# A change to a kernel

A Trainium2 kernel in Tile. Each change is traced through the code before it is run; then its result is given, and at the end why.

## The inputs

From the reference program:

~~~python
D_MODEL = 1024
BATCH = 1
SEQ = 2048
DEPTH = 1
GRID_W = 64
CTX_LEN = 256
D_RWKV = 512
D_CONV = 512
RWKV_HEAD = 64
RWKV_HEADS = D_RWKV // RWKV_HEAD
CONV_WIDTH = 3
LORA_W = 64
LORA_A = 64
LORA_G = 128
N_EXPERTS = 16
EC_CAPACITY = 2
D_EXPERT = 1024
NORM_EPS = 1e-6
GN_EPS = 64e-5
RWKV_COLS = 3 * D_RWKV + LORA_W + LORA_A + LORA_G
CONV_COLS = 3 * D_CONV
D_IN = RWKV_COLS + CONV_COLS
kernel_name = "hybrid_rwkv7_shortconv_ecmoe_dit_block"
_drawn_inputs = setup_inputs
def setup_inputs(seed: int = 0) -> dict:
    key = jax.random.key(seed)
    ks = jax.random.split(key, 28)
    L = DEPTH
    nrm = lambda k, shape, scale: jax.random.normal(k, shape, jnp.float32) * scale
    return {
        'x': nrm(ks[0], (BATCH, SEQ, D_MODEL), 1.0),
        'c': nrm(ks[1], (BATCH, D_MODEL), 1.0),
        'ctx': nrm(ks[2], (BATCH, CTX_LEN, D_MODEL), 1.0),
        'c_ctx': nrm(ks[3], (D_MODEL,), 1.0),
        'ada_w': nrm(ks[4], (L, D_MODEL, 6 * D_MODEL), 0.5 * D_MODEL ** -0.5),
        'ada_b': nrm(ks[5], (L, 6 * D_MODEL), 0.02),
        'norm1_g': 1.0 + nrm(ks[6], (L, D_MODEL), 0.02),
        'norm2_g': 1.0 + nrm(ks[7], (L, D_MODEL), 0.02),
        'w_in': nrm(ks[8], (L, D_MODEL, D_IN), D_MODEL ** -0.5),
        'shift_mu': jax.random.uniform(ks[9], (L, RWKV_COLS), jnp.float32),
        'w0': jax.random.uniform(ks[10], (L, 2, D_RWKV), jnp.float32, minval=-6.0, maxval=1.0),
        'w_lora_up': nrm(ks[11], (L, 2, LORA_W, D_RWKV), 0.1 * LORA_W ** -0.5),
        'a0': nrm(ks[12], (L, 2, D_RWKV), 0.5),
        'a_lora_up': nrm(ks[13], (L, 2, LORA_A, D_RWKV), LORA_A ** -0.5),
        'k_k': 0.85 + nrm(ks[14], (L, D_RWKV), 0.05),
        'k_a': 1.0 + nrm(ks[15], (L, D_RWKV), 0.05),
        'r_k': nrm(ks[16], (L, RWKV_HEADS, RWKV_HEAD), 0.1),
        'g_lora_up': nrm(ks[17], (L, LORA_G, D_RWKV), LORA_G ** -0.5),
        'gn_g': 1.0 + nrm(ks[18], (L, D_RWKV), 0.02),
        'gn_b': nrm(ks[19], (L, D_RWKV), 0.02),
        'conv_w': nrm(ks[20], (L, CONV_WIDTH, D_CONV), CONV_WIDTH ** -0.5),
        'w_out': nrm(ks[21], (L, D_RWKV + D_CONV, D_MODEL), (D_RWKV + D_CONV) ** -0.5),
        'router_w': nrm(ks[22], (L, D_MODEL, N_EXPERTS), D_MODEL ** -0.5),
        'exp_w_gate': nrm(ks[23], (L, N_EXPERTS, D_MODEL, D_EXPERT), D_MODEL ** -0.5),
        'exp_w_up': nrm(ks[24], (L, N_EXPERTS, D_MODEL, D_EXPERT), D_MODEL ** -0.5),
        'exp_w_down': nrm(ks[25], (L, N_EXPERTS, D_EXPERT, D_MODEL), D_EXPERT ** -0.5),
        'final_g': 1.0 + nrm(ks[26], (D_MODEL,), 0.02),
    }
def setup_inputs(seed=0):
    import zlib
    import numpy as np
    out = dict(_drawn_inputs(seed))
    spreads = {}
    factors = {'ctx': 23.193,
     'c_ctx': 36.049,
     'norm1_g': 5.161,
     'norm2_g': 29.875,
     'w_lora_up': 64.0,
     'a0': 2.826,
     'k_k': 48.224,
     'k_a': 5.524,
     'gn_g': 200.0,
     'gn_b': 200.0,
     'final_g': 21.856,
     'w0': 3.101}
    for name, (base, spread) in spreads.items():
        noise = np.random.default_rng([zlib.crc32(name.encode()), seed]).standard_normal(out[name].shape)
        drawn = base * np.exp(spread * noise) if base else spread * noise
        out[name] = __import__('jax').numpy.asarray(drawn.astype(out[name].dtype))
    for name, factor in factors.items():
        out[name] = (out[name] * factor).astype(out[name].dtype)
    return out
~~~

## The kernel

This version passes the check below. Parts that the changes do not touch are left out, as marked.

~~~python
from contextlib import ExitStack
import concourse.bass as bass
import concourse.tile as tile
from concourse import mybir
from concourse._compat import with_exitstack
F32 = mybir.dt.float32
F32R = mybir.dt.float32r
BF = mybir.dt.bfloat16
I32 = mybir.dt.int32
AF = mybir.ActivationFunctionType
OP = mybir.AluOpType
AX = mybir.AxisListType
# ... lines 13 to 16 left out
KT = 8
# ... lines 18 to 20 left out
H = 8
HP = 4
C = 64
NCC = TC // C
NCL = T // C
# ... lines 26 to 33 left out
def _dap(t, off, ap):
    a = t[tuple(slice(None) for _ in t.shape)] if not isinstance(t, bass.AP) else t
    return bass.AP(tensor=a.tensor, offset=a.offset + off, ap=ap)
def consts(ctx, tc, k, I):
    nc = tc.nc
    p = ctx.enter_context(tc.tile_pool(name="consts", bufs=1))
# ... lines 40 to 42 left out
    k.ident = p.tile([128, 128], F32, name="ident")
    nc.vector.tensor_scalar(k.ident, jp, 0.0, None, op0=OP.is_equal)
# ... lines 45 to 64 left out
def split(k, nc, H_, L_, src, heng, leng=None):
    if heng == "act":
        nc.scalar.copy(H_, src)
    elif heng == "pool":
        nc.gpsimd.tensor_copy(H_, src)
    else:
        nc.vector.tensor_copy(H_, src)
    (leng or nc.vector).tensor_tensor(L_, src, H_.bitcast(F32), op=OP.subtract)
def ada_first(ctx, tc, k, I, pool, psum, RH, RL):
# ... lines 74 to 80 left out
    rows = []
    for q in range(4):
        r = k.bp.tile([2, 512], F32, name="adarow", tag="ev", bufs=5)
        nc.scalar.dma_start(r, _dap(I["adab_a"], q * 512, [[0, 2], [1, 512]]))
        rows.append(r)
    nrt = pool.tile([128, 2, 2048], F32, name="adaw2", tag="nrb", bufs=1)
    w = [(RH if i % 2 else RL)([128, 2048], F32, "adaw") for i in range(6)] + [nrt[:, 0], nrt[:, 1]]
    for i in range(KT):
        (nc.sync if i % 2 else nc.scalar).dma_start(w[i], I["ada_a"][i])
    ps = [psum.tile([2, 512], F32, name=f"adp{q}", tag=("pw", "acc")[q // 2], bufs=2) for q in range(4)]
    for kt in range(KT):
        for q in range(4):
# ... lines 93 to 99 stand in the diff
    n1 = k.cv[:, n0:n0 + 8]
    nc.vector.tensor_copy(k.modB, pt[:, 0:8])
    nc.vector.scalar_tensor_tensor(k.modA, pt[:, 8:16], 1.0, n1.unsqueeze(2).to_broadcast([128, 8, 2]), op0=OP.add,
                                   op1=OP.mult)
def ada_gen(tc, k, I, S):
    nc = tc.nc
# ... lines 106 to 108 left out
    for part in range(8):
        acc = bp.tile([128, 512], F32, name="adacc", tag="ev", bufs=5)
        for kt in range(0, KT, 2):
            w = bp.tile([128, 2, 512], F32, name="adaw2", tag="xt", bufs=2)
            nc.sync.dma_start(w, I["ada_b"][part, kt:kt + 2].rearrange("k p n -> p k n"))
            for q in range(2):
                if kt + q == 0:
                    nc.scalar.activation(acc, w[:, q], AF.Copy, scale=k.sc[:, 0, 0:1])
                else:
                    nc.scalar.activation(w[:, q], w[:, q], AF.Copy, scale=k.sc[:, kt + q, 0:1])
                    nc.gpsimd.tensor_tensor(acc, acc, w[:, q], op=OP.add)
        ps = k.bps.tile([128, 512], F32, name="pj")
        if part < 4:
            for b in range(4):
                nc.tensor.matmul(ps[:, b:b + 1], acc[:, b * 128:b * 128 + 128], k.ones[:, 0:1], start=True, stop=True)
            bb = k.cv[:, b0 + 4 * part:b0 + 4 * part + 4]
            cs = slice(4 * (part % 2), 4 * (part % 2) + 4)
            if part < 2:
# ... lines 127 to 132 left out
        else:
            r = bp.tile([1, 512], F32, name="adar", tag="ev", bufs=5)
            nc.sync.dma_start(r, I["ada_rows"][part // 2 - 2:part // 2 - 1, (part % 2) * 512:(part % 2) * 512 + 512])
            nc.tensor.matmul(ps[0:1], k.ones[:, 0:1], acc, start=True, stop=True)
            nc.vector.tensor_tensor(r, ps[0:1], r, op=OP.add)
            nc.sync.dma_start(S["GR"][part // 2 - 2:part // 2 - 1, (part % 2) * 512:(part % 2) * 512 + 512], r)
        yield
class Rot:
    def __init__(self, srcs):
        self.srcs = srcs
        self.n = 0
    def __call__(self, shape, dt, name):
        p, tag, bufs = self.srcs[self.n % len(self.srcs)]
        self.n += 1
# ... lines 147 to 153 stand in the diff
    for half in range(2):
        w = k.bp.tile([128, KT // 2, 128], F32, name="wr", bufs=2)
        nc.sync.dma_start(w, I["w_in"][b][:, half * KT // 2:(half + 1) * KT // 2])
        wH = k.bp.tile([128, KT // 2, 128], F32R, name="wH", bufs=3)
        wL = k.bp.tile([128, KT // 2, 128], F32R, name="wL", bufs=3)
        split(k, nc, wH, wL, w, "act")
        hs.append((wH, wL))
    return hs
def block_mm(nc, ws, tiles, outs):
    for (hH, hL), ps in zip(tiles, outs):
        m = 0
        for kt in range(KT):
            wH, wL = ws[kt // (KT // 2)]
            kw = kt % (KT // 2)
            for wa, ha in ((wH, hH), (wH, hL), (wL, hH)):
                nc.tensor.matmul(ps, wa[:, kw, :], ha[:, kt, :], start=m == 0, stop=m == 3 * KT - 1)
                m += 1
def proj_phase(ctx_, tc, k, I, S):
    nc = tc.nc
    bp = k.bp
    with ExitStack() as ctx:
        pool = ctx.enter_context(tc.tile_pool(name="pj", bufs=2))
        psum = ctx.enter_context(tc.tile_pool(name="pjps", bufs=2, space=bass.MemoryType.PSUM))
# ... lines 177 to 179 left out
        ada_first(ctx, tc, k, I, pool, psum, RH, RL)
# ... lines 181 to 196 left out
        hsel = pool.tile([128, H], F32, name="hsel", bufs=1)
# ... lines 198 to 201 left out
        nc.vector.tensor_scalar(hsel, jp[:, 0:H], pf, None, op0=OP.is_equal)
# ... lines 203 to 206 left out
        for q, nm in enumerate(("wup2", "aup2")):
            upr = pool.tile([128, 2, 512], F32, name="upr", tag="kd", bufs=2)
            nc.scalar.dma_start(upr, I[nm])
            nc.scalar.copy(upH[:, q], upr)
            rows = slice(64 * q, 64 * q + 64)
            nc.vector.tensor_tensor(upL[rows], upr[rows], upH[rows, q].bitcast(F32), op=OP.subtract)
# ... lines 213 to 216 left out
        split(k, nc, gupH, gupL, gupr, "act")
        halo = pool.tile([128, 14, 2, PR], F32, name="halo", bufs=1)
        gn = pool.tile([128, 2, 512], F32, name="gn", bufs=1)
        nc.scalar.dma_start(gn, _dap(I["gnrows"], 0, [[0, 128], [512, 2], [1, 512]]))
        def prep_tile(src, r0, which, spill):
            xs = []
            for j in range(2):
# ... lines 224 to 229 left out
                nc.vector.tensor_scalar(m, ss, 1.0 / D, EPS, op0=OP.mult, op1=OP.add)
                s = pool.tile([128, 1], F32, name="sss", bufs=4)
                nc.scalar.activation(s, m, AF.Sqrt)
                r = pool.tile([128, 1], F32, name="ssr", bufs=4)
                nc.vector.reciprocal(r, s)
                nc.vector.tensor_scalar(x, x, r, None, op0=OP.mult)
# ... lines 236 to 242 stand in the diff
                        nc.tensor.transpose(pt[:, q, j * 128:j * 128 + 128], xs[j][:, kt * 128:kt * 128 + 128], k.ident)
                h = bp.tile([128, 2, 256], F32, name="htmp", tag="ev", bufs=5)
                for q in range(2):
                    kt = 2 * k2 + q
                    nc.scalar.activation(h[:, q], pt[:, q], AF.Identity, scale=k.modA[:, kt, which:which + 1],
                                         bias=k.modB[:, kt, which:which + 1])
                ks = slice(2 * k2, 2 * k2 + 2)
                split(k, nc, hH[:, ks], hL[:, ks], h, "dve")
                if spill:
                    nc.sync.dma_start(_dap(S["HS"], 2 * k2 * 128 * T + r0, [[T, 128], [128 * T, 2], [1, 256]]), h)
            return hH, hL
        r64 = lambda z: z.rearrange("p (r w) -> p r w", w=W_ROW)
        def to_heads(t, j, mult, t0, n):
            w = mult * NTOK
            return _dap(t, j * 16 * w + mult * t0, [[64 * w, H], [w, 16], [1, mult * n]])
        def evac_lat(b, p, ps):
# ... lines 259 to 268 left out
            nc.scalar.copy(e[:, 2:10, 0:W_ROW], ps.rearrange("p (r w) -> p r w", w=W_ROW))
# ... lines 270 to 272 left out
        def evac_ctx(ps):
# ... lines 274 to 276 left out
            nc.scalar.copy(e[:, 1:1 + TC], ps)
            return e
        SH = (-1, 1, -PR, PR)
        def mixed(b, u, e, q):
            t0, n, i0 = u
            nr = n // W_ROW
            segs = [(slice(0, 128), (b - 1 if b < 9 else b - 10) % 4)] if b not in (0, 9) else [(slice(32 * g, 32 * g + 32), g) for g in range(4)]
            if t0 < TC:
                base = r64(e[:, 1:1 + TC])
                view = lambda rows, g: r64(e[rows, (0 if g % 2 == 0 else 2):(0 if g % 2 == 0 else 2) + TC])
            else:
                base = e[:, i0:i0 + nr, 0:W_ROW]
                ef = e.rearrange("p r w -> p (r w)")
                def view(rows, g):
                    if g >= 2:
                        d = 1 if g == 3 else -1
                        return e[rows, i0 + d:i0 + d + nr, 0:W_ROW]
                    o = i0 * PR + SH[g]
                    if g == 1:
                        return e[rows, i0:i0 + nr, 1:1 + W_ROW]
                    return ef[rows, o:o + nr * PR].rearrange("p (r w) -> p r w", w=PR)[:, :, 0:W_ROW]
            nc.scalar.activation(q, base, AF.Copy, scale=omu[:, b:b + 1])
            for rows, g in segs:
                nc.vector.scalar_tensor_tensor(q[rows], view(rows, g), k.cv[rows, mu0 + b:mu0 + b + 1], q[rows],
# ... lines 301 to 303 left out
        def post_wa(units, es):
# ... lines 305 to 307 left out
            for u, e in zip(units, es):
                t0, n, _ = u
# ... lines 310 to 313 left out
                for z in range(2):
                    nc.sync.dma_start(q[64 * z:64 * z + 64, :n],
                                      _dap(S["WA"], 16 * z * NTOK + t0, [[32 * NTOK, 4], [NTOK, 16], [1, n]]))
                cs = slice(t0 - n0, t0 - n0 + n)
                nc.scalar.activation(q[0:64, :n], q[0:64, :n], AF.Tanh)
                split(k, nc, xw[0:64, cs], xw[64:128, cs], q[0:64, :n], "dve")
                split(k, nc, xa[64:128, cs], xa[0:64, cs], q[64:128, :n], "dve")
            xwa["w"], xwa["a"], xwa["o"] = xw, xa, n0
        def post_k(j, units, es):
            for iu, (u, e) in enumerate(zip(units, es)):
                t0, n, _ = u
# ... lines 325 to 334 left out
                ps = psum.tile([128, 512], F32, name="acc")
                for i in range(4):
                    sq = pool.tile([128, 512], F32, name="sq", tag="sg", bufs=2)
                    nc.scalar.activation(sq[:, :n], kq[:, i, :n], AF.Square, scale=cvs(k, "kk", i))
# ... lines 339 to 347 left out
        def post_r(j, units, es):
            for u, e in zip(units, es):
                t0, n, _ = u
# ... lines 351 to 357 left out
        def post_kd(j, units):
            for u in units:
                t0, n, _ = u
# ... lines 361 to 364 left out
                for d in range(2):
                    ch = slice(j * 128, j * 128 + 128)
                    bk = pool.tile([128, 8, 2, C], F32, name="bk", tag="kd", bufs=2)
                    zs = []
                    for z, xx in enumerate((xwa["w"], xwa["a"])):
                        rows = slice(64 * z, 64 * z + 64)
                        pw = psum.tile([128, 512], F32, name="pw")
                        nc.tensor.matmul(pw[:, :n], upH[:, z, d, ch], xx[:, o:o + n], start=True, stop=False)
                        nc.tensor.matmul(pw[:, :n], upL[rows, d, ch], xx[rows, o:o + n], start=False, stop=True)
                        zs.append(pw[:, :n])
# ... lines 375 to 380 left out
                    kd, kb = bk[:, :nb, 1], bk[:, :nb, 0, ::-1] if d else bk[:, :nb, 0]
# ... lines 382 to 386 left out
                    nc.sync.dma_start(to_heads(S["KBD"][d], j, 2, t0, n), bk[:, :nb].rearrange("p c x t -> p (c x t)"))
                    bks.append(bk)
                if t0 < TC:
                    continue
                t = pool.tile([128, 8, C], F32, name="bt", tag="q", bufs=2)
# ... lines 392 to 394 left out
                if j == 0:
                    st["b", t0] = psum.tile([128, 4, H], F32, name="acc")
# ... lines 397 to 402 left out
                if j == 3:
                    st["o", t0] = pool.tile([128, 4, H], F32, name="bo")
# ... lines 405 to 407 left out
        def post_v(j, units, es):
            for u, e in zip(units, es):
                t0, n, _ = u
# ... lines 411 to 417 left out
                for a in range(0, n, 128):
                    m = min(128, n - a)
                    ps = psum.tile([128, 4, H, 16], F32, name="pw")
                    for i in range(4):
                        nc.tensor.transpose(ps[:m, i].rearrange("p h c -> p (h c)"), vq[:, i, a:a + m], k.ident)
                    v = pool.tile([128, H, 4, 16], F32, name="vt", tag="sg", bufs=2)
                    nc.scalar.copy(v[:m].rearrange("p h g c -> p g h c"), ps[:m])
                    vf = v.rearrange("p h g c -> p (h g c)")
                    nc.sync.dma_start(S["V"][t0 + a:t0 + a + m, :], vf[:m])
# ... lines 427 to 429 left out
                    nc.gpsimd.tensor_tensor(w[:m].rearrange("p (h c) -> p h c", c=C), v[:m].rearrange("p h g c -> p h (g c)"),
                                            st["o", t0][:m, a // 128].unsqueeze(2).to_broadcast([m, H, C]), op=OP.mult)
# ... lines 432 to 434 left out
        def post_g(units, es):
            for u, e in zip(units, es):
                t0, n, _ = u
# ... lines 438 to 444 left out
                split(k, nc, gH[:, :n], gL[:, :n], q[:, :n], "dve")
                for a in range(0, n, 128):
                    m = min(128, n - a)
                    ps = psum.tile([128, 512], F32, name="pw")
# ... lines 449 to 454 left out
                    nc.scalar.copy(st["g", t0][:m, a // 128], ps[:m])
# ... lines 456 to 459 left out
        for p in range(4):
            tiles = []
            if p == 0:
                tiles.append(prep_tile(I["ctx"], 0, 1, False))
            for q in range(2):
                tiles.append(prep_tile(I["x"], p * 512 + q * 256, 0, True))
            if p == 0:
                units = [(0, TC, 0), (TC, 448, 2)]
            elif p < 3:
                units = [(TC + p * 512 - 64, 512, 1)]
            else:
# ... lines 471 to 477 stand in the diff
                    block_mm(nc, ws, tiles[:1], [pc[:, :TC]])
                    es.append(evac_ctx(pc[:, :TC]))
                elif p == 0:
                    es.append(None)
                block_mm(nc, ws, tiles[-2:], [ps[:, 0:256], ps[:, 256:512]])
                e = evac_lat(b, p, ps)
                es += [e] * (len(units) - len(es))
                while queue:
                    queue.pop(0)()
                if b == 0:
                    queue.append(lambda u=units, z=es: post_wa(u, z))
                elif b < 5:
                    queue.append(lambda u=units, z=es, j=b - 1: post_k(j, u, z))
                elif b < 9:
                    queue.append(lambda u=units, z=es, j=b - 5: post_r(j, u, z))
                    queue.append(lambda u=units, j=b - 5: post_kd(j, u))
                elif b == 9:
                    queue.append(lambda u=units, z=es: post_g(u, z))
                else:
                    queue.append(lambda u=units, z=es, j=b - 10: post_v(j, u, z))
        for f in queue:
            f()
def conv_gen(tc, k, I, S):
# ... lines 501 to 504 left out
    for p in range(4):
        tiles = []
        for q in range(2):
            hH = bp.tile([128, KT, 256], F32R, name="hH", tag="hH", bufs=2)
            hL = bp.tile([128, KT, 256], F32R, name="hL", tag="hL", bufs=2)
            for half in range(2):
                r = bp.tile([128, KT // 2, 256], F32, name="hr", tag="xt", bufs=2)
                nc.sync.dma_start(r, _dap(S["HS"], half * KT // 2 * 128 * T + p * 512 + q * 256,
                                          [[T, 128], [128 * T, KT // 2], [1, 256]]))
                ks = slice(half * KT // 2, (half + 1) * KT // 2)
                split(k, nc, hH[:, ks], hL[:, ks], r, "act")
            tiles.append((hH, hL))
        yield
        last = p == 3
        for j in range(4):
            pss = []
            cu = bp.tile([128, 515], F32, name="cu", tag="ev", bufs=5)
            b1 = bp.tile([128, 515], F32, name="cb", tag="ev", bufs=5)
            for part in range(3):
                ws = load_block(tc, k, I, 14 + 3 * j + part)
                ps = k.bps.tile([128, 512], F32, name="pj")
                block_mm(nc, ws, tiles, [ps[:, 0:256], ps[:, 256:512]])
                if part == 0:
                    nc.scalar.copy(cu[:, 2:514], ps)
                elif part == 1:
                    nc.gpsimd.tensor_copy(cu[:, 0:2], hal[:, j, 0:2])
                    nc.vector.tensor_tensor(cu[:, 2:514], ps, cu[:, 2:514], op=OP.mult)
                    if last:
                        nc.gpsimd.memset(cu[:, 514:515], 0.0)
                    else:
                        nc.gpsimd.tensor_copy(hal[:, j, 0:2], cu[:, 512:514])
                else:
                    nc.gpsimd.tensor_copy(b1[:, 0:1], hal[:, j, 2:3])
                    nc.scalar.copy(b1[:, 1:513], ps)
# ... lines 539 to 542 left out
                    nc.scalar.activation(t[:, :n], cu[:, 0:n], AF.Copy, scale=cvs(k, "cw", j))
# ... lines 544 to 547 left out
                    lo = 1 if p == 0 else 0
                    o = p * 512 - 1 + lo
                    nc.sync.dma_start(S["CV"][j][:, o:o + n - lo], t[:, lo:n])
                yield
def wkv_phase(ctx_, tc, k, I, S, fill):
    nc = tc.nc
    with ExitStack() as ctx:
        sb = ctx.enter_context(tc.tile_pool(name="wkv", bufs=2))
        st = ctx.enter_context(tc.tile_pool(name="wst", bufs=1))
        psum = ctx.enter_context(tc.tile_pool(name="wps", bufs=1, space=bass.MemoryType.PSUM))
        masks = []
        for d in range(2):
            mask = st.tile([128, 128], F32, name=f"mask{d}")
            nc.gpsimd.memset(mask, 1.0)
            for half in range(2):
                for ar in range(2):
                    ss = -1 if half == 0 or d == 0 else 1
                    ts = 1 if ar == 0 or d == 0 else -1
                    v = mask[64 * half:64 * half + 64, 64 * ar:64 * ar + 64]
                    nc.gpsimd.affine_select(v, v, pattern=[[ts, 64]], compare_op=OP.is_ge if ar else OP.is_gt, fill=0.0,
                                            base=-63 * (ss + ts) // 2, channel_multiplier=ss)
            masks.append(mask)
        Sb = [[st.tile([128, HP, 128], F32, name=f"Sb{d}{q}") for q in range(2)] for d in range(2)]
        for d in range(2):
            for q in range(2):
                nc.gpsimd.memset(Sb[d][q], 0.0)
        order = [[(True, c) for c in range(NCC)] + [(False, c) for c in range(NCL)],
# ... lines 575 to 580 stand in the diff
        def prep(s, d):
            isctx, c = order[d][s]
            c0 = c if d == 0 else c - 1
            t0 = tok0(isctx, c0)
            n = 2 * C
            ct = sb.tile([128, HP, n], F32, name="inc", bufs=2)
            nc.sync.dma_start(ct, _dap(S["C_"][d], t0, [[NTOK, 128], [128 * NTOK, HP], [1, n]]))
            bk = sb.tile([128, HP, 2, 2, C], F32, name="bk", bufs=6)
            ar = sb.tile([128, HP, 2, 2, C], F32, name="ar", bufs=6)
            nr = ar if d == 0 else sb.tile([128, HP, 2, 2, C], F32, name="nr", bufs=1)
            for t, src in ((bk, S["KBD"][d]), (nr, S["NR"])):
                nc.sync.dma_start(t.rearrange("p h c x t -> p h (c x t)"),
                                  _dap(src, 2 * t0, [[2 * NTOK, 128], [256 * NTOK, HP], [1, 2 * n]]))
            cv = lambda t: t.rearrange("p h (c t) -> p (h c) t", t=C)
            em = sb.tile([128, HP * 2, C + 1], F32, name="em", bufs=1)
            ep = sb.tile([128, HP * 2, C + 1], F32, name="ep", bufs=1)
            nc.gpsimd.memset(em[:, :, 0:1], 1.0)
            nc.gpsimd.memset(ep[:, :, 0:1], 1.0)
            nc.scalar.activation(em[:, :, 1:], cv(ct), AF.Exp, scale=-LAM)
            nc.scalar.activation(ep[:, :, 1:], cv(ct), AF.Exp, scale=LAM)
            pc = sb.tile([128, HP * 2], F32, name="pc", bufs=9)
            nc.gpsimd.tensor_copy(pc, em[:, :, C])
            if d == 0:
                fa, fr, fb = em[:, :, 0:C], em[:, :, 1:], ep[:, :, 1:]
            else:
                fa, fr, fb = ep[:, :, 1:], ep[:, :, 0:C], em[:, :, 0:C]
            xv = lambda t, x: t.rearrange("p h c x t -> p (h c) x t")[:, :, x]
            rev = lambda v: v[:, :, ::-1] if d else v
            for t, i0, i1, e in ((xv(ar, 0), rev(xv(nr, 0)), rev(fa), nc.vector), (xv(bk, 0), xv(bk, 0), rev(fb), nc.vector),
                                 (xv(bk, 1), xv(bk, 1), fb, nc.vector), (xv(ar, 1), xv(nr, 1), fr, nc.gpsimd)):
                e.tensor_tensor(t, i0, i1, op=OP.mult)
            fl = lambda t, q: t.rearrange("p h c x t -> p h c (x t)")[:, :, q]
# ... lines 613 to 639 stand in the diff
            nc.scalar.copy(bt, pt)
            slots[s, d][2] = bt
            uv = sb.tile([128, H, C], F32, name="uv", bufs=4)
            nc.sync.dma_start(uv[64:128], _dap(S["V"], tok0(isctx, c) * 512, [[512, 64], [64, H], [1, 64]]))
            slots[s, d][3] = uv
        def solve(n):
            ti, to = S["TI"][n], S["TO"][n]
            x = sb.tile([128, 32, 32], F32, name="x", bufs=1)
            X = sb.tile([128, 16, 32], F32, name="X", bufs=1)
            nc.sync.dma_start(x, _dap(ti, 0, [[0, 2], [1024, 64], [1, 1024]]))
            for par in range(2):
                nc.sync.dma_start(X[64 * par:64 * par + 64], _dap(ti, 32 * par, [[1024, 64], [64, 16], [1, 32]]))
            for t in range(1, 31):
                r = (t + 1) // 2
                m = 31 - t
                tmp = sb.tile([128, 128], F32, name="tmp")
                tv = tmp[:, :r * m].rearrange("p (a b) -> p a b", b=m)
                nc.vector.tensor_tensor(tv, X[:, 0:r, t:t + 1].to_broadcast([128, r, m]),
                                        x[:, t:t + 1, t + 1:].to_broadcast([128, r, m]), op=OP.mult)
                nc.vector.tensor_tensor(X[:, 0:r, t + 1:], X[:, 0:r, t + 1:], tv, op=OP.add)
            xf = X.rearrange("p a b -> p (a b)")
            for par in range(2):
# ... lines 662 to 687 stand in the diff
                isctx, c = order[d][s]
                ar, g, bt, uv, pc = slots.pop((s, d))
                so, sn = Sb[d][s % 2], Sb[d][(s + 1) % 2]
                wy = psum.tile([128, H, C], F32, name=f"wy{d}")
                for p in range(HP):
# ... lines 693 to 699 stand in the diff
                st_.append((isctx, c, ar, g, bt, uv, pc, so, sn, wy, w))
            for d in range(2):
# ... lines 702 to 708 stand in the diff
                if s < NS - 1:
                    sp = psum.tile([128, HP, C], F32, name="ps", tag="pu", bufs=2)
                    for h in range(H):
                        r = slice(64 * (h % 2), 64 * (h % 2) + 64)
                        nc.tensor.matmul(sp[r, h // 2], bt[:, h // 2, r], uv[:, h], start=True, stop=True)
                    f = pc if d == 0 else slots[s + 1, d][4]
                    sc = sb.tile([128, HP, C], F32, name="sc", bufs=4)
                    if s == 0:
                        nc.vector.tensor_copy(sc, sp)
                    else:
                        nc.vector.tensor_tensor(sc, sp, Sc[d], op=OP.add)
                    for par in range(2):
                        r = slice(64 * par, 64 * par + 64)
                        nc.vector.tensor_tensor(sn[r, :, 64 * par:64 * par + 64], sc[r],
                                                f[r].unsqueeze(2).to_broadcast([64, HP, C]), op=OP.mult)
                    nc.gpsimd.tensor_tensor(sc, sc, f.unsqueeze(2).to_broadcast([128, HP, C]), op=OP.mult)
                    Sc[d] = sc
            for d in range(2):
# ... lines 727 to 733 stand in the diff
                                      w[64:128].rearrange("p h t -> p (h t)"))
        Sc = [None, None]
        NG = NS // 2
        def look(s):
            if s % 2:
# ... lines 739 to 754 stand in the diff
        look(-3)
        solve(0)
        fill(2)
        look(-1)
        for s in range(NS):
            chain(s)
            look(s)
            fill(75 // 20 + 1 if s < 20 else 100, s >= 20)
        fill(0, True)
        fill(0, True)
def first_half(tc, k, I, S):
    with ExitStack() as ctx:
        shared_pools(ctx, tc, k)
        proj_phase(ctx, tc, k, I, S)
        fill = filler(tc, k, I, S)
        wkv_phase(ctx, tc, k, I, S, fill)
OUT_ORDER = [z for i in range(8) for z in (7 - i, 8 + i)]
def load_wo(tc, k, I, S, half):
# ... lines 773 to 775 left out
    for n in range(2):
        g = bp.tile([128, 512], F32, name="g1row", tag="wr", bufs=2)
        nc.sync.dma_start(g, _dap(S["GR"], 512 * n, [[0, 128], [1, 512]]))
        gr.append(g)
    res = []
    for kt in range(4):
        if kt % 2 == 0:
            H_ = bp.tile([128, 2, D], F32R, name="woH", tag="hH", bufs=2)
            L_ = bp.tile([128, 2, D], F32R, name="woL", tag="hL", bufs=2)
        w = bp.tile([128, D], F32, name="wo", tag="xt", bufs=2)
        nc.sync.dma_start(w, I["w_out"][4 * half + kt])
        for n in range(2):
            cs = slice(512 * n, 512 * n + 512)
            nc.vector.tensor_tensor(w[:, cs], w[:, cs], gr[n], op=OP.mult)
        split(k, nc, H_[:, kt % 2], L_[:, kt % 2], w, "act")
        res.append((H_[:, kt % 2], L_[:, kt % 2]))
    return res
def wo_mm(nc, ps, aH, aL, wo, n):
    cs = slice(n * 512, n * 512 + 512)
    m = 0
    for kt in range(4):
        wH, wL = wo[kt]
        for a, b in ((aH, wH), (aH, wL), (aL, wH)):
            nc.tensor.matmul(ps, a[:, kt], b[:, cs], start=m == 0, stop=m == 11)
            m += 1
def conv_out_gen(tc, k, I, S):
# ... lines 802 to 805 left out
    for i in OUT_ORDER:
# ... lines 807 to 810 left out
        nc.sync.dma_start(cv, _dap(S["CV_"], r0, [[T, 128], [128 * T, 4], [1, 128]]))
        aH = bp.tile([128, 4, 128], F32R, name="caH", tag="wH", bufs=3)
        aL = bp.tile([128, 4, 128], F32R, name="caL", tag="wL", bufs=3)
        split(k, nc, aH, aL, cv, "act")
        for n in range(2):
            ps = k.bps.tile([128, 512], F32, name="pj")
            wo_mm(nc, ps, aH, aL, wo, n)
            cs = slice(n * 512, n * 512 + 512)
# ... lines 819 to 821 left out
def out_gen(tc, k, I, S):
# ... lines 823 to 830 left out
    nc.vector.tensor_tensor(rb, rt, k.mod2B.unsqueeze(2).to_broadcast([128, KT, NE]), op=OP.mult)
    nc.vector.tensor_tensor(rt, rt, k.mod2A.unsqueeze(2).to_broadcast([128, KT, NE]), op=OP.mult)
    pb = k.bps.tile([128, 512], F32, name="pj")
# ... lines 834 to 837 left out
    for i in OUT_ORDER:
        yield
        r0 = i * 128
        y, y1, gg, vb = (bp.tile([128, H, C], F32, name=nm, tag="ev", bufs=5) for nm in ("oy", "oy1", "ogg", "ovb"))
# ... lines 842 to 849 left out
        mean = sm("omean", H)
        nc.vector.tensor_reduce(mean, y, AX.X, OP.add)
        nc.vector.tensor_scalar(mean, mean, 1.0 / C, None, op0=OP.mult)
        nc.vector.tensor_tensor(y, y, mean.unsqueeze(2).to_broadcast([128, H, C]), op=OP.subtract)
        nc.scalar.activation(y1, y, AF.Square)
        vr = sm("ovr", H)
        nc.vector.tensor_reduce(vr, y1, AX.X, OP.add)
        nc.vector.tensor_scalar(vr, vr, 1.0 / C, GN_EPS, op0=OP.mult, op1=OP.add)
        rs = sm("ors", H)
        nc.scalar.activation(rs, vr, AF.Sqrt)
        nc.vector.reciprocal(rs, rs)
        nc.vector.tensor_tensor(y, y, rs.unsqueeze(2).to_broadcast([128, H, C]), op=OP.mult)
        nc.gpsimd.tensor_tensor(y, y, gg, op=OP.mult)
        nc.vector.tensor_tensor(y, y, vb, op=OP.add)
        pt = k.bps.tile([128, 4, 128], F32, name="pT", tag="pj")
        for q in range(4):
            nc.tensor.transpose(pt[:, q], fl(y)[:, q * 128:q * 128 + 128], k.ident)
        aH = bp.tile([128, 4, 128], F32R, name="oaH", tag="wH", bufs=3)
        aL = bp.tile([128, 4, 128], F32R, name="oaL", tag="wL", bufs=3)
        split(k, nc, aH, aL, pt, "act")
        for n in range(2):
            ps = k.bps.tile([128, 512], F32, name="pj")
            wo_mm(nc, ps, aH, aL, wo, n)
            cs = slice(n * 512, n * 512 + 512)
            nc.vector.tensor_tensor(x[:, cs], ps, x[:, cs], op=OP.add)
        nc.sync.dma_start(S["ACC"][r0:r0 + 128, :], x)
        junk = bp.tile([128, D], BF, name="ojunk", tag="wL", bufs=3)
# ... lines 877 to 883 left out
        for hh in range(2):
            pt = k.bps.tile([128, 4, 128], F32, name="pT", tag="pj")
            for q in range(4):
                kt = 4 * hh + q
                nc.tensor.transpose(pt[:, q], x[:, kt * 128:kt * 128 + 128], k.ident)
            z = bp.tile([128, 4, 128], F32, name="oxt", tag="wH", bufs=3)
            nc.scalar.copy(z, pt)
            xt.append(z)
        pl = k.bps.tile([128, 512], F32, name="pj")
# ... lines 893 to 895 left out
        for n in range(2):
            xn = bp.tile([128, 512], F32, name="oxn", tag="wr", bufs=2)
            nc.scalar.activation(xn, x[:, 512 * n:512 * n + 512], AF.Copy, scale=r2)
            nc.sync.dma_start(S["XN"][r0:r0 + 128, 512 * n:512 * n + 512], xn)
def weave(a, b, n):
    for i, _ in enumerate(a):
# ... lines 902 to 905 left out
def filler(tc, k, I, S):
    todo = [weave(conv_gen(tc, k, I, S), ada_gen(tc, k, I, S), 6), conv_out_gen(tc, k, I, S)]
    last = [out_gen(tc, k, I, S)]
    def fill(n, out=False):
        while n > 0 and todo:
            try:
                next(todo[0])
                n -= 1
            except StopIteration:
                todo.pop(0)
        if out and last:
            try:
                next(last[0])
            except StopIteration:
                last.pop()
    return fill
def late_consts(ctx, tc, k):
    p = ctx.enter_context(tc.tile_pool(name="late", bufs=1))
    k.aff = p.tile([128, 2, NE, 8], F32, name="aff")
    k.pos = p.tile([128, 2, 128], F32, name="pos")
def gate_phase(ctx_, tc, k, I, S):
    nc = tc.nc
    with ExitStack() as ctx:
        st = ctx.enter_context(tc.tile_pool(name="ost", bufs=1))
# ... lines 930 to 933 left out
        nc.vector.tensor_tensor(lg, lg, mx.unsqueeze(2).to_broadcast([128, nt, NE]), op=OP.subtract)
# ... lines 935 to 938 left out
        nc.vector.tensor_tensor(k.aff.rearrange("p b e s -> p s b e"), lg.rearrange("p (s b) e -> p s b e", b=2),
                                rc.rearrange("p (s b) -> p s b", b=2).unsqueeze(3).to_broadcast([128, 8, 2, NE]),
                                op=OP.mult)
def topk_phase(ctx_, tc, k, I, S):
    nc = tc.nc
    with ExitStack() as ctx:
        sb = ctx.enter_context(tc.tile_pool(name="tk", bufs=2))
        st = ctx.enter_context(tc.tile_pool(name="tks", bufs=1))
        psum = ctx.enter_context(tc.tile_pool(name="tkps", bufs=2, space=bass.MemoryType.PSUM))
# ... lines 948 to 959 left out
        nc.gpsimd.affine_select(t8, b8, pattern=[[1, 128]], compare_op=OP.is_gt, fill=0.0, base=0,
                                channel_multiplier=-1)
        A = st.tile([128, 256], F32, name="A")
        pa = psum.tile([128, 2, 128], F32, name="pa", bufs=1)
        for b in range(2):
            nc.tensor.transpose(pa[:, b], k.aff[:, b].rearrange("p e s -> p (e s)"), k.ident)
# ... lines 966 to 970 left out
        def count(th, op):
# ... lines 972 to 974 left out
            ps = psum.tile([128, 1], F32, name="pc")
# ... lines 976 to 986 left out
        ps = count(tf, OP.is_gt)
# ... lines 988 to 992 left out
            pp = psum.tile([128, 1], F32, name="pc")
# ... lines 994 to 1010 left out
def moe_phase(ctx_, tc, k, I, S, out):
    nc = tc.nc
    with ExitStack() as ctx:
        sb = ctx.enter_context(tc.tile_pool(name="m", bufs=2))
        st = ctx.enter_context(tc.tile_pool(name="ms", bufs=1))
        psum = ctx.enter_context(tc.tile_pool(name="mps", bufs=2, space=bass.MemoryType.PSUM))
# ... lines 1017 to 1020 left out
        slots = st.tile([128, 256], BF, name="slots")
# ... lines 1022 to 1063 left out
        def wpiece(src):
            w = sb.tile([128, 1024], F32, name="wr", bufs=4)
            nc.sync.dma_start(w, src)
            wH = sb.tile([128, 1024], F32R, name="wH", bufs=5)
            wL = sb.tile([128, 1024], F32R, name="wL", bufs=5)
            split(k, nc, wH, wL, w, "act")
            return wH, wL
        def expert(e):
# ... lines 1072 to 1074 left out
            for k2 in range(KT // 2):
                pt = psum.tile([128, 2, 256], F32, name="pT")
# ... lines 1077 to 1088 left out
            for f in range(FB):
                pp = []
                for nm in ("w_gate", "w_up"):
                    wH, wL = wpiece(I[nm][e, f])
                    ps = psum.tile([128, 256], F32, name="pg")
                    i = 0
                    for kt in range(KT):
                        ws = slice(kt * 128, kt * 128 + 128)
# ... lines 1097 to 1108 left out
            for f in range(FB):
                wH, wL = wpiece(I["w_down"][e, f])
# ... lines 1111 to 1148 left out
    S = scratch(lambda n, s, dt: dp.tile(s, dt, name=n))
# ... lines 1150 to 1156 left out
    S = {"V": mk("V", [NTOK, 512], F32), "GG": mk("GG", [T, 512], F32), "VB": mk("VB", [T, 512], F32), "WA": mk("WA", [128, NTOK], F32),
         "HS": mk("HS", [KT, 128, T], F32), "CV_": mk("CV", [4, 128, T], F32)}
# ... lines 1159 to 1164 left out
        S[nm] = [mk(f"{nm}{n}", [64, 1024], F32) for n in range((NCC + NCL) // 2)]
# ... lines 1166 to 1171 left out
def layout(inputs):
# ... lines 1173 to 1176 left out
    pm = lambda n: np.concatenate([perm64 + 64 * i for i in range(n // 64)])
# ... lines 1178 to 1244 left out
~~~

## The check

Each version is built for the chip and then run in the instruction-level simulator with its race detector on. The run must end, and the outputs must be finite and agree with the reference within bounds. A version can fail by a data race, a semaphore race, a deadlock, NaN or inf, wrong values, a read of memory that it has not written, or a refusal by the build. The simulator fills memory that was never written with NaN and refuses most reads of bytes that still belong to an earlier tile. Tile gives a tile its slot at its first write; tiles of one tag take their slots in the order in which the code first writes them, while other ready work may be reordered; a deadlock over slots is found when the kernel is built.

## Change 1, to the kernel above

~~~diff
--- before.py
+++ after.py
@@ -93,7 +93,7 @@
             nc.tensor.matmul(ps[q], k.sc[:, kt], w[kt][:, q * 512:q * 512 + 512], start=kt == 0, stop=kt == KT - 1)
     for q in range(4):
         nc.vector.tensor_tensor(rows[q], ps[q], rows[q], op=OP.add)
-    pt = psum.tile([128, 16, 2], F32, name="adt", tag="pt", bufs=2)
+    pt = psum.tile([128, 16, 2], F32, name="adt", tag="pt", bufs=1)
     for b in range(16):
         nc.tensor.transpose(pt[:, b], rows[b // 4][:, b % 4 * 128:b % 4 * 128 + 128], k.ident[0:2, 0:2])
     n0 = COLV["n1"][0]
@@ -147,7 +147,7 @@
         return p.tile(shape, dt, name=name, tag=tag, bufs=bufs)
 def shared_pools(ctx, tc, k):
     k.bp = ctx.enter_context(tc.tile_pool(name="sh", bufs=2))
-    k.bps = ctx.enter_context(tc.tile_pool(name="shps", bufs=2, space=bass.MemoryType.PSUM))
+    k.bps = ctx.enter_context(tc.tile_pool(name="shps", bufs=1, space=bass.MemoryType.PSUM))
 def load_block(tc, k, I, b):
     nc = tc.nc
     hs = []
@@ -236,7 +236,7 @@
                 xs.append(x)
             hH, hL = RH([128, KT, 256], F32R, "hH"), RL([128, KT, 256], F32R, "hL")
             for k2 in range(KT // 2):
-                pt = psum.tile([128, 2, 256], F32, name="pt")
+                pt = psum.tile([128, 2, 256], F32, name="pt", bufs=1)
                 for q in range(2):
                     kt = 2 * k2 + q
                     for j in range(2):
@@ -471,7 +471,7 @@
                 units = [(TC + p * 512 - 64, 320, 1), (TC + p * 512 + 256, 256, 6)]
             for b in range(14):
                 ws = load_block(tc, k, I, b)
-                ps = k.bps.tile([128, 512], F32, name="pj")
+                ps = psum.tile([128, 512], F32, name="pj")
                 es = []
                 if p == 0 and not 5 <= b <= 9:
                     pc = psum.tile([128, 512], F32, name="pw")
@@ -575,6 +575,7 @@
                  [(True, c) for c in reversed(range(NCC))] + [(False, c) for c in reversed(range(NCL))]]
         NS = NCC + NCL
         slots = {}
+        hx = lambda h: h % 2 * HP + h // 2
         pre = {}
         def tok0(isctx, c):
             return c * C if isctx else TC + c * C
@@ -613,27 +614,27 @@
             for q in range(2):
                 ss = s + q if d == 0 else s + 1 - q
                 pre[ss, d] = (fl(ar, q), fl(bk, q), pc.rearrange("p (h c) -> p h c", c=2)[:, :, q])
-        def front(s, d):
-            isctx, c = order[d][s]
-            ar, bk, pc = pre.pop((s, d))
-            g = sb.tile([128, 2, HP, 2 * C], F32, name="g", bufs=8)
-            for par in range(2):
-                pg = psum.tile([128, HP, 2 * C], F32, name="pg")
-                rows = slice(64 * par, 64 * par + 64)
-                for p in range(HP):
-                    nc.tensor.matmul(pg[:, p], bk[rows, p], ar[rows, p], start=True, stop=True)
-                nc.vector.tensor_tensor(g[:, par], pg, masks[d][:, None, :].to_broadcast([128, HP, 2 * C]), op=OP.mult)
-            slots[s, d] = [ar, g, bk, None, pc]
-            lane = (d * 2 + s % 2) * 16
+        def front(s):
+            g = sb.tile([128, 2, 2, HP, 2 * C], F32, name="g", bufs=4)
+            for d in range(2):
+                ar, bk, pc = pre.pop((s, d))
+                for par in range(2):
+                    pg = psum.tile([128, HP, 2 * C], F32, name="pg", bufs=2)
+                    rows = slice(64 * par, 64 * par + 64)
+                    for p in range(HP):
+                        nc.tensor.matmul(pg[:, p], bk[rows, p], ar[rows, p], start=True, stop=True)
+                    nc.vector.tensor_tensor(g[:, d, par], pg, masks[d][:, None, :].to_broadcast([128, HP, 2 * C]),
+                                            op=OP.mult)
+                slots[s, d] = [ar, g.rearrange("p d a b c -> p d (a b) c"), bk, None, pc]
             ti = S["TI"][s // 2]
+            gf = g.rearrange("p d a b c -> p (d a b) c")
             for b in range(2):
                 rows = slice(32 * b, 32 * b + 32)
-                nc.sync.dma_start(_dap(ti, (lane + 8 * b) * 1024, [[32, 32], [1024, 8], [1, 32]]),
-                                  g[rows, :, :, 32 * b:32 * b + 32].rearrange("p a b c -> p (a b) c"))
+                nc.sync.dma_start(_dap(ti, (32 * b + 16 * (s % 2)) * 1024, [[32, 32], [1024, 16], [1, 32]]), gf[rows, :, rows])
         def tokmaj(s, d):
             isctx, c = order[d][s]
             bk = slots[s, d][2]
-            pt = psum.tile([128, HP, 128], F32, name="pbt", tag="pm")
+            pt = psum.tile([128, HP, 128], F32, name="pbt", tag="pg", bufs=2)
             for p in range(HP):
                 nc.tensor.transpose(pt[:, p, :], bk[:, p], k.ident)
             bt = sb.tile([128, HP, 128], F32, name="bt", bufs=4)
@@ -662,26 +663,24 @@
                 nc.gpsimd.memset(xf[64 * par:64 * par + 64, par:512:34], 1.0)
             for par in range(2):
                 nc.sync.dma_start(_dap(to, 32 * par, [[1024, 64], [64, 16], [1, 32]]), X[64 * par:64 * par + 64])
-        def merge(s, d):
-            ar, g, bt, uv, pc = slots[s, d]
+        def merge(s):
+            g = slots[s, 0][1].rearrange("p d h c -> p (d h) c")
             to = S["TO"][s // 2]
-            lane = (d * 2 + s % 2) * 16
             for b in range(2):
                 rows = slice(32 * b, 32 * b + 32)
-                nc.sync.dma_start(g[rows, :, :, rows].rearrange("p a b c -> p (a b) c"),
-                                  _dap(to, (lane + 8 * b) * 1024, [[32, 32], [1024, 8], [1, 32]]))
+                nc.sync.dma_start(g[rows, :, rows], _dap(to, (32 * b + 16 * (s % 2)) * 1024,
+                                                         [[32, 32], [1024, 16], [1, 32]]))
             lo, hi = slice(0, 32), slice(32, 64)
-            tn = sb.tile([32, 8, 32], F32, name="tn")
-            nc.vector.transpose(tn, g[lo, :, :, lo].rearrange("p a b c -> p (a b) c"))
-            pm = psum.tile([64, 8, 32], F32, name="pm")
-            z = sb.tile([64, 8, 32], F32, name="z")
-            for h in range(8):
-                nc.tensor.matmul(pm[hi, h], g[lo, h // 4, h % 4, hi], tn[:, h], start=True, stop=True)
-            nc.scalar.copy(z[hi], pm[hi])
-            pm2 = psum.tile([64, 8, 32], F32, name="pm")
-            for h in range(8):
-                nc.tensor.matmul(pm2[lo, h], z[hi, h], g[hi, h // 4, h % 4, hi], start=True, stop=True)
-            nc.scalar.copy(g[lo, :, :, hi].rearrange("p a b c -> p (a b) c"), pm2[lo])
+            tz = sb.tile([64, 16, 32], F32, name="tz", bufs=2)
+            nc.vector.transpose(tz[lo], g[lo, :, lo])
+            pm = psum.tile([64, 16, 32], F32, name="pm")
+            for h in range(16):
+                nc.tensor.matmul(pm[hi, h], g[lo, h, hi], tz[lo, h], start=True, stop=True)
+            nc.scalar.copy(tz[hi], pm[hi])
+            pm2 = psum.tile([64, 16, 32], F32, name="pm")
+            for h in range(16):
+                nc.tensor.matmul(pm2[lo, h], tz[hi, h], g[hi, h, hi], start=True, stop=True)
+            nc.scalar.copy(g[lo, :, hi], pm2[lo])
         def chain(s):
             st_ = []
             for d in range(2):
@@ -693,7 +692,7 @@
                     nc.tensor.matmul(wy[:, 2 * p:2 * p + 2], ar[:, p], so[:, p], start=p == 0, stop=False,
                                      skip_group_check=True)
                 for h in range(H):
-                    nc.tensor.matmul(wy[0:64, h], g[64:128, h % 2, h // 2, 0:64], uv[64:128, h], start=False, stop=True,
+                    nc.tensor.matmul(wy[0:64, h], g[64:128, d, hx(h), 0:64], uv[64:128, h], start=False, stop=True,
                                      skip_group_check=True)
                 w = sb.tile([128, H, C], F32, name="w")
                 nc.scalar.copy(w[0:64], wy[0:64])
@@ -702,7 +701,7 @@
                 isctx, c, ar, g, bt, uv, pc, so, sn, wy, w = st_[d]
                 pu = psum.tile([64, H, C], F32, name="pu", bufs=2)
                 for h in range(H):
-                    nc.tensor.matmul(pu[:, h], g[0:64, h % 2, h // 2, 0:64], w[0:64, h], start=True, stop=True)
+                    nc.tensor.matmul(pu[:, h], g[0:64, d, hx(h), 0:64], w[0:64, h], start=True, stop=True)
                 nc.scalar.copy(uv[0:64], pu)
             for d in range(2):
                 isctx, c, ar, g, bt, uv, pc, so, sn, wy, w = st_[d]
@@ -727,7 +726,7 @@
                 isctx, c, ar, g, bt, uv, pc, so, sn, wy, w = st_[d]
                 if not isctx:
                     for h in range(H):
-                        nc.tensor.matmul(wy[64:128, h], g[:, h % 2, h // 2, 64:128], uv[:, h], start=False, stop=True,
+                        nc.tensor.matmul(wy[64:128, h], g[:, d, hx(h), 64:128], uv[:, h], start=False, stop=True,
                                          skip_group_check=True)
                     nc.scalar.copy(w[64:128], wy[64:128])
                     nc.sync.dma_start(_dap(S["Y"][d], c * C * 512, [[512, 64], [1, 512]]),
@@ -739,16 +738,15 @@
                 n = (s + 3) // 2
                 if n < NG:
                     for q in range(2):
-                        for d in range(2):
-                            front(2 * n + q, d)
+                        front(2 * n + q)
                 if n + 1 < NG:
                     for d in range(2):
                         prep(2 * n + 2, d)
             elif s // 2 + 1 < NG:
                 solve(s // 2 + 1)
             if 0 <= s + 1 < NS:
+                merge(s + 1)
                 for d in range(2):
-                    merge(s + 1, d)
                     tokmaj(s + 1, d)
         for d in range(2):
             prep(0, d)
~~~

### Trace

1. Hunks in order.
- `ada_first`: `adt`, tag `pt` in `pjps`, bufs 2 to 1.
- `shared_pools`: `shps` (tag `pj`) bufs 2 to 1.
- `prep_tile`: `pt` bufs 1.
- Block loop: `ps` moves from `k.bps` to `pjps`, new tag `pj`, 2 slots.
- `hx(h) = h % 2 * HP + h // 2` added.
- `front` takes both directions: `g` is [128,2,2,4,128] with bufs 4, `pg` bufs 2, new TI lanes, and `slots` holds `g.rearrange("p d a b c -> p d (a b) c")`.
- `tokmaj`: `pbt` moves from tag `pm` to tag `pg`.
- `merge` takes both directions: `tz` replaces `tn` and `z`, `pm` is [64,16,32], new TO lanes.
- `chain`: three `g` operands become `g[rows, d, hx(h), cols]`.
- `look`: one `front` and one `merge` per step.

2. PSUM banks. The Trainium skill, page "PSUM — Partial Sum Buffer", gives 8 banks of 2 KiB per partition. In `proj_phase`, `pjps` holds pt 1 + pw 2 + acc 2 + pj 2 = 7 banks, and `shps` adds 1, giving 8. In `wkv_phase`: wy0 1, wy1 1, pu 2, pg 2, pm 1 (16×32×4 = 2048 B), shps 1, again 8. `pbt` is 4×128×4 = 2048 B, equal to `pg`. Both phases fit exactly.

3. Does one `pt` slot block? `adt` is read by the writes of `k.modB` and `k.modA` and is then free. In `prep_tile`, each `pt` is read by its two activations, which need `modA` and an `ev` slot, not a later `pt`. The trips k2 = 0..3 serialise and finish.

4. Does one `shps` slot block? In `conv_gen`, part 0's `ps` is read by `nc.scalar.copy(cu[:, 2:514], ps)`, part 1's by the multiply, and part 2's by the copy into `b1`, each before the next allocation in code. In `out_gen`, `pt` is consumed by `split(k, nc, aH, aL, pt, "act")` before `wo_mm` writes `ps`, and `z` copies out each `pT` before `pl`. The readers of `pb` and `pl` are in left-out lines. `ada_gen` reads `ps` before its `yield` in the printed branch. No printed pair of `pj` tiles is live at once.

5. Lanes of TI and TO. The new lane is 32b + 16(s%2) + (d·8 + a·4 + p), 16 lanes per DMA. s=0: b=0 covers lanes 0–15, b=1 covers 32–47. s=1: lanes 16–31 and 48–63. All 64 rows of the [64,1024] tensor are written once before `solve`, whose highest offset is 63·1024 + 1023. `solve` treats each lane alike, and `merge` reads with the same expression. `gf[rows, :, rows]` is [32,16,32], matching `[[32,32],[1024,16],[1,32]]`. The regrouping `(d h)` on the stored view has d stride 1024 and h stride 128 with 8 heads, so 1024 = 8×128 and it merges cleanly.

6. Head index. `hx(0)=0`, `hx(1)=4`, `hx(2)=1`, `hx(7)=7`. Index a·4+b with a = h%2 and b = h//2 is the old `g[.., h % 2, h // 2]`, now under `d`. `front` writes `g[:, d, par]` for all four (d, par) before the TI DMAs read it.

7. `g` slots. One tile is 2·2·4·128·4 = 8192 B, four slots give 32 KiB, the same as 8 × 4096 B. `look(-3)` writes g0 and g1, `look(-1)` writes g2 and g3, `chain(0)` and `chain(1)` release g0 and g1, then `look(1)` writes g4 and g5. In a middle trip, `look(9)` writes g12 and g13 while g10 and g11 are live and g8, g9 are released. The last `front` comes at n = NG−1. At most four tiles are live.

8. Tag `pg` shared by `pg` and `pbt`. Each `pg` is read by its mask multiply into `g`, and each `pbt` by `nc.scalar.copy(bt, pt)`. In `look(1)` the order is eight `pg` tiles, then `pbt` for (2,0) and (2,1). The multiplies need g4, freed by `chain(0)`, which precedes them in code. `bt` has 4 slots and `chain` pops two per step. No wait points forward in code order. Row tiles `par` 0 and 1 write separate live `pg` tiles, so they use separate banks.

9. `merge` operands. `nc.vector.transpose(tz[lo], g[lo, :, lo])` works on 16 blocks of 32×32 in partitions 0–31. The first matmul takes `g[lo, h, hi]` and `tz[lo, h]`, both starting at partition 0, and writes `pm[hi]`. The second takes `tz[hi, h]` and `g[hi, h, hi]`, both starting at partition 32. `tz[hi]` is written by `nc.scalar.copy(tz[hi], pm[hi])` for all 16 heads before that read. `pm2` waits for the one `pm` slot, which the same copy frees. Every matmul has `start=True, stop=True`, so each overwrites its own 32 columns. `tz` takes 2048 B × 2 = 4096 B, against 1024 B × 2 for each of `tn` and `z`: no growth.

10. Order change in `look`. `merge(s+1)` runs once before both `tokmaj`. It reads only `slots[s,0][1]`, set in `front`, and `tokmaj` touches index 2 and 3. `merge(1)` in `look(0)` reads TO[0], written by `solve(0)`. `merge(2)` in `look(1)` reads TO[1], written by `solve(1)` in `look(0)`. Removed: the separate `pm` slot waits between `pbt` and `pm`; the data dependencies on `bk` and `bt` remain tracked per tile.

11. Are PSUM bits disturbed? `wy{d}` keeps its own bank through its open group, and the new `start=True` matmuls land in `pm` and `pg` banks. The `wy` group is opened by `start=p == 0`, unchanged.

12. Weighing. The bank counts are 8 of 8 in both phases, the lane maps agree between `front` and `merge`, and `hx` reproduces the old indexing. The riskiest new access is the `merge` DMA into `g[rows, :, rows]` from TO, which matches `front` through the shared offset `(32 * b + 16 * (s % 2)) * 1024`. The remaining risk is a slot cycle through the single `pj` bank in lines left out. The forecast is a pass.

Verdict before the run: it passes the check (chance of passing: 77 in 100).

### Result

The version passed the check.

## Why change 1 passed

A near version failed with a data race:

~~~text
PsumBankConflict: PSUM bank conflict (core 0): PE WRITE(pg_6779) and the earlier PE WRITE(pg_6779) both use PSUM bank 1, partitions 0-31, and nothing orders them: the earlier instruction is PE instruction #3704 and engine PE is only synchronized with PE instructions through #3699. PSUM collision: two Tensor Engine matmuls from different row tiles (stationary operands at SBUF partitions 0 and 64, tiling mode 64x128) write the same PSUM bank quadrant (partitions 0-127 and 0-127) without ordering. The PE array runs different row tiles of one tiling mode concurrently; on trn2 this is NRT error 1004 (PSUM_COLLISION) at 4 or more fp32 columns per matmul and silently wrong sums at 1-2 columns.
[cut]
~~~

From that version to this one (the hunks that bear on the fault; 10 others are left out):

~~~diff
--- before.py
+++ after.py
@@ -614,35 +615,33 @@
                 ss = s + q if d == 0 else s + 1 - q
                 pre[ss, d] = (fl(ar, q), fl(bk, q), pc.rearrange("p (h c) -> p h c", c=2)[:, :, q])
-        def products(s, d, g, x):
-            ar, bk = slots[s, d][:2]
-            pg = psum.tile([128, H, C], F32, name="pg", bufs=2)
-            for h in range(H):
-                rows = slice(64 * (h % 2), 64 * (h % 2) + 64)
-                nc.tensor.matmul(pg[:, h], bk[rows, h // 2], ar[rows, h // 2, 64 * x:64 * x + 64], start=True, stop=True)
-            nc.vector.tensor_tensor(g, pg, masks[d][:, None, 64 * x:64 * x + 64].to_broadcast([128, H, C]), op=OP.mult)
-        def front(s, d):
-            ar, bk, pc = pre.pop((s, d))
-            g = sb.tile([128, H, C], F32, name="ga", bufs=12)
-            slots[s, d] = [ar, bk, pc, g, None, None, None]
-            products(s, d, g, 0)
-            lane = (d * 2 + s % 2) * 16
+        def front(s):
+            g = sb.tile([128, 2, 2, HP, 2 * C], F32, name="g", bufs=4)
+            for d in range(2):
+                ar, bk, pc = pre.pop((s, d))
+                for par in range(2):
+                    pg = psum.tile([128, HP, 2 * C], F32, name="pg", bufs=2)
+                    rows = slice(64 * par, 64 * par + 64)
+                    for p in range(HP):
+                        nc.tensor.matmul(pg[:, p], bk[rows, p], ar[rows, p], start=True, stop=True)
+                    nc.vector.tensor_tensor(g[:, d, par], pg, masks[d][:, None, :].to_broadcast([128, HP, 2 * C]),
+                                            op=OP.mult)
+                slots[s, d] = [ar, g.rearrange("p d a b c -> p d (a b) c"), bk, None, pc]
             ti = S["TI"][s // 2]
+            gf = g.rearrange("p d a b c -> p (d a b) c")
             for b in range(2):
                 rows = slice(32 * b, 32 * b + 32)
-                nc.sync.dma_start(_dap(ti, (lane + 8 * b) * 1024, [[32, 32], [1024, 8], [1, 32]]),
-                                  g[rows, :, 32 * b:32 * b + 32])
-        def back(s, d):
+                nc.sync.dma_start(_dap(ti, (32 * b + 16 * (s % 2)) * 1024, [[32, 32], [1024, 16], [1, 32]]), gf[rows, :, rows])
+        def tokmaj(s, d):
             isctx, c = order[d][s]
-            sl = slots[s, d]
-            if not isctx:
-                sl[4] = sb.tile([128, H, C], F32, name="gb", bufs=4)
-                products(s, d, sl[4], 1)
+            bk = slots[s, d][2]
             pt = psum.tile([128, HP, 128], F32, name="pbt", tag="pg", bufs=2)
             for p in range(HP):
-                nc.tensor.transpose(pt[:, p, :], sl[1][:, p], k.ident)
-            sl[5] = sb.tile([128, HP, 128], F32, name="bt", bufs=4)
-            nc.scalar.copy(sl[5], pt)
-            sl[6] = sb.tile([128, H, C], F32, name="uv", bufs=4)
-            nc.sync.dma_start(sl[6][64:128], _dap(S["V"], tok0(isctx, c) * 512, [[512, 64], [64, H], [1, 64]]))
+                nc.tensor.transpose(pt[:, p, :], bk[:, p], k.ident)
+            bt = sb.tile([128, HP, 128], F32, name="bt", bufs=4)
+            nc.scalar.copy(bt, pt)
+            slots[s, d][2] = bt
+            uv = sb.tile([128, H, C], F32, name="uv", bufs=4)
+            nc.sync.dma_start(uv[64:128], _dap(S["V"], tok0(isctx, c) * 512, [[512, 64], [64, H], [1, 64]]))
+            slots[s, d][3] = uv
         def solve(n):
             ti, to = S["TI"][n], S["TO"][n]
~~~

The exposed place is `pg` in `front`. Its matmuls take `bk[rows, p]` from partitions 0–63 for `par` 0 and 64–127 for `par` 1, which are two row tiles. The deciding rule comes from the message, and the Trainium skill, page "PSUM — Partial Sum Buffer", agrees: unordered matmuls from different row tiles of one tiling mode must not write one bank quadrant.

What keeps it right is that `pg = psum.tile([128, HP, 2 * C], F32, name="pg", bufs=2)` stands inside `for par in range(2)`. Each tile fills one bank (4×128×4 = 2048 B) and takes four matmuls of one row tile. The next tile gets the other slot, or waits until its slot's reader has finished. With one slot before the change, that wait on the mask multiply was the protection.

In the near version, `products` allocated one `pg` of `[128, H, C]` (8×64×4 = 2048 B) outside the head loop, while `rows = slice(64 * (h % 2), 64 * (h % 2) + 64)` alternated with `h`. The message reports this: two PE writes of `pg_6779`, stationary operands at partitions 0 and 64, bank 1. By those start partitions, the pair is one even and one odd head. At 64 columns per matmul, the message gives error 1004 on trn2. Neither version on a chip: not run.

The trace in hindsight. Step 8 decided it: "Row tiles `par` 0 and 1 write separate live `pg` tiles". In `merge` the two row tiles write different quadrants, `pm[hi]` and `pm2[lo]`, and step 9 has `pm2` wait for the copy out of `pm` as well. Step 12 named the `merge` DMA as riskiest, whereas the near version failed on the `pg` row tiles.

Step 8 is loose in one point: only four of the eight multiplies in `look(1)` write g4; the other four write g5, whose slot `chain(1)` frees, also earlier in code.

Step 2's count of 8 banks assumed no further PSUM tag in left-out lines, and step 4 rested on unseen readers of `pb` and `pl`. The pass settles both for the build: the banks fit, and the single `pj` slot forms no cycle.

To carry over. When a change regroups matmuls whose stationary operands start at different partitions (0 and 64 here), check which PSUM tile each writes. Different row tiles of one tiling mode that would write one bank quadrant need separate tiles, or a wait or an explicit drain between them.
